# A change to a kernel

A Trainium2 kernel in raw Bass. Each change is traced through the code before it is run; then its result is given, and at the end why.

## The inputs

From the reference program:

~~~python
D_MODEL = 1024
BATCH = 1
SEQ = 512
DEPTH = 1
CHUNK = 64
D_RNN = 1024
RNN_BLOCKS = 16
RNN_BLOCK_DIM = D_RNN // RNN_BLOCKS
CONV_WIDTH = 4
LRU_C = 8.0
N_HEADS = 16
N_KV_HEADS = 4
HEAD_DIM = 64
D_ATTN = N_HEADS * HEAD_DIM
D_KV = N_KV_HEADS * HEAD_DIM
IDX_HEADS = 8
IDX_DIM = 64
TOPK_MAX = 256
D_FF = 4 * D_MODEL
N_BRANCHES = 2
EPS = 1e-6
SPLITS = (D_RNN, D_RNN, D_ATTN, D_KV, D_KV, IDX_HEADS * IDX_DIM, IDX_DIM, IDX_HEADS, N_BRANCHES * D_MODEL)
D_IN = D_RNN + D_RNN + D_ATTN + D_KV + D_KV + IDX_HEADS * IDX_DIM + IDX_DIM + IDX_HEADS + N_BRANCHES * D_MODEL
MEM_LEN = 256
GLA_HEADS = 4
GLA_DK = 64
GLA_DV = 128
GLA_RANK = 16
GLA_TAU = 16.0
GLA_CHUNK = 64
SWA_HEADS = 8
SWA_KV_HEADS = 2
SWA_DH = 64
WINDOW = 128
REL_BUCKETS = 32
REL_MAX_DIST = 128
CROSS_HEADS = 4
CROSS_DH = D_MODEL // CROSS_HEADS
D_FF_2 = 2816
CONV_WIDTH_2 = 3
GLA_KW = GLA_HEADS * GLA_DK
GLA_VW = GLA_HEADS * GLA_DV
SWA_QW = SWA_HEADS * SWA_DH
SWA_KVW = SWA_KV_HEADS * SWA_DH
def setup_inputs(seed=0):
    out = dict(first_inputs(seed))
    for name, value in second_inputs(seed + 1).items():
        if name != "x":
            out[name + "_2"] = value
    return out
def setup_inputs(seed=0):
    import zlib
    import numpy as np
    out = dict(_drawn_inputs(seed))
    spreads = {}
    factors = {'norm1_w': 3.591,
     'rg_ba': 8.0,
     'rg_bx': 8.0,
     'q_norm_w': 8.0,
     'k_norm_w': 8.0,
     'idx_k_norm_w': 6.307,
     'gate_b': 8.0,
     'norm2_w': 2.814,
     'norm_mix_2': 4.761,
     'b_alpha_2': 3.636,
     'gla_gain_2': 8.0,
     'sinks_2': 45.048,
     'norm_cross_2': 8.0,
     'norm_mem_2': 8.0,
     'norm_ffn_2': 15.76,
     'conv_b_2': 32.405,
     'norm_final_2': 8.076}
    for name, (base, spread) in spreads.items():
        noise = np.random.default_rng([zlib.crc32(name.encode()), seed]).standard_normal(out[name].shape)
        drawn = base * np.exp(spread * noise) if base else spread * noise
        out[name] = __import__('jax').numpy.asarray(drawn.astype(out[name].dtype))
    for name, factor in factors.items():
        out[name] = (out[name] * factor).astype(out[name].dtype)
    return out
~~~

## The kernel

This version passes the check below. Parts that the changes do not touch are left out, as marked.

~~~python
from contextlib import ExitStack
import numpy as np
import concourse.bass as bass
from concourse import mybir
F32 = mybir.dt.float32
F32R = mybir.dt.float32r
BF16 = mybir.dt.bfloat16
I32 = mybir.dt.int32
ALU = mybir.AluOpType
ACT = mybir.ActivationFunctionType
AX = mybir.AxisListType.X
ds = bass.ds
P = 128
T = 512
# ... lines 15 to 17 left out
MEM = 256
# ... lines 19 to 35 left out
J_MEM = 172
J_OC = 188
# ... lines 38 to 73 left out
def build(nc, w_all, x_t, mem_t, vecs, consts, sel_c, rg_w, consts2, row_table, out):
    with ExitStack() as ctx:
        def sb(name, shape, dt=F32):
            return ctx.enter_context(nc.sbuf_tensor(name, shape, dt))
        def sem(name):
            return ctx.enter_context(nc.semaphore(name))
# ... lines 80 to 82 left out
        a_hi = sb("a_hi", [P, KT, T], F32R)
        a_lo = sb("a_lo", [P, KT, T], F32R)
# ... lines 85 to 88 left out
        ident = cst[:, 0:P]
# ... lines 90 to 103 left out
        arena = sb("arena", [P, 38, T])
        x = arena[:, 30:38, :]
        def tiles(i, n=1):
            return arena[:, i:i + n, :]
# ... lines 108 to 122 left out
        gate = arena[:, 19, :]
# ... lines 124 to 128 left out
        rg = [arena[:, 0, :], arena[:, 1, :]]
        rc = [arena[:, 2, :], arena[:, 3, :]]
        rr = [arena[:, 4, :], arena[:, 5, :]]
        ri = [arena[:, 6, :], arena[:, 7, :]]
        ra = [arena[:, 36, :], arena[:, 37, :]]
        rt = [arena[:, 8, :], arena[:, 19, :]]
# ... lines 135 to 141 left out
        g_qd = tiles(19, 4)
        g_ki = tiles(23, 2)
        g_ke = tiles(25, 2).rearrange("p a b -> p (a b)").rearrange("p (t c) -> p t c", c=256)
        g_bc = tiles(27, 2)
        g_e = arena[:, 29, :]
        g_vt = [arena[:, i, :].rearrange("p (t c) -> p t c", c=P) for i in (27, 28, 29, 0)]
        g_st = flat(tiles(4, 4)).rearrange("p (a n c) -> p a n c", a=2, c=P)
        g_at = [arena[:, i, :] for i in (1, 2, 3, 12)]
        g_o = tiles(23, 4)
        s_kz = tiles(2, 2)
        s_vz = tiles(17, 2).rearrange("p g (t c) -> p g t c", c=P)
        s_bias = flat(tiles(4, 4)).rearrange("p (h c) -> p h c", c=256)
        s_toep = flat(tiles(19, 4)).rearrange("p (h c) -> p h c", c=256)
        s_p = [flat(tiles(i, 2)).rearrange("p (n c) -> p n c", c=256) for i in (19, 21)]
        s_pt = [flat(tiles(i, 2)).rearrange("p (n c) -> p n c", c=P) for i in (27, 0)]
        s_y = tiles(13, 4)
        row_sb = arena[:, 29, :]
        c_q = tiles(0, 8)
# ... lines 160 to 166 stand in the diff
        f_u = [flat(tiles(i, 2))[:, 0:PAD + T] for i in (0, 2)]
        f_c = [arena[:, 4, :], arena[:, 5, :]]
        f_s = arena[:, 6, :]
        f_h = arena[:, 7, :]
        o_out = tiles(8, 8)
        job_ps = [ctx.enter_context(nc.psum_tensor(f"job{i}", [P, T], F32)) for i in range(2)]
        s_ps = [ctx.enter_context(nc.psum_tensor(f"score{i}", [P, T], F32)) for i in range(3)]
        t_ps = [ctx.enter_context(nc.psum_tensor(f"turn{i}", [P, T], F32)) for i in range(2)]
        o_ps = ctx.enter_context(nc.psum_tensor("o", [P, T], F32))
        rnn_ps = ((s_ps[0], s_ps[1]), (s_ps[2], o_ps))
        sums = o_ps[:, 0:P].rearrange("p (t c) -> p t c", c=32)
        raw_landed = [sem(f"raw_landed{i}") for i in range(SLOTS)]
        x_landed = [sem(f"x_landed{i}") for i in range(4)]
        SEMS = {}
        def s(name):
            if name not in SEMS:
                SEMS[name] = sem(name)
            return SEMS[name]
# ... lines 185 to 192 left out
        def _(sp):
# ... lines 194 to 197 left out
            with sp.Fori(1, J_END // SLOTS) as i:
# ... lines 199 to 203 left out
        def _(pool):
            nc.gpsimd.memset(rbuf[:], 0.0).then_inc(s("zeroed"), 1)
            with pool.Fori(0, J_END // SLOTS) as i:
# ... lines 207 to 226 left out
        def _(pe):
            mm, tp = nc.tensor.matmul, nc.tensor.transpose
            def block_of(k, kts, hi, lo, n=T, last=7, pieces=False):
                sl, ps = k % SLOTS, job_ps[k % 2]
                for kt in kts:
# ... lines 232 to 234 left out
                    mm(ps[:, 0:n], w_hi[:, sl, c], hi[:, kt, 0:n], start=kt == 0, stop=False)
                    mm(ps[:, 0:n], w_hi[:, sl, c], lo[:, kt, 0:n], start=False, stop=False)
                    ins = mm(ps[:, 0:n], w_lo[:, sl, c], hi[:, kt, 0:n], start=False, stop=kt == last)
# ... lines 238 to 240 left out
            def open_job(k, m=0):
                if not early(k, m):
                    pe.wait_ge(s("lo_ready"), m * (4 * PIECES) + (k + 1) * PIECES)
                if not (isinstance(m, int) and k + 4 * m < 2):
                    pe.wait_ge(s("job_taken"), 4 * m + (k - 1))
            def job(k, hi, lo, m=0, n=T, last=7, tiles_ready=None):
                open_job(k, m)
                if tiles_ready is None:
                    block_of(k, range(last + 1), hi, lo, n, last, early(k, m)).then_inc(s("job_done"), 1)
                    return
                counts, base = tiles_ready
                for kt in range(last + 1):
                    pe.wait_ge(counts, base + kt + 1)
                    ins = block_of(k, [kt], hi, lo, n, last, early(k, m))
                ins.then_inc(s("job_done"), 1)
            def sum_stat(src, col, rhs):
                for t in range(QT):
                    ins = mm(sums[:, t, col:col + 2], src[:, t * P:t * P + P], rhs, start=True, stop=True)
                return ins
            def turn_stat(c):
                pe.wait_ge(s("st_inv"), c + 1)
                for t in range(QT):
                    ins = tp(s_ps[2][:, t * P:t * P + P], rbuf[:, t, :], ident)
                ins.then_inc(s("st_turn"), 1)
            def spread(t, ps):
                return mm(ps, sel[:, t, :], row[0:SEL_ROWS, :], start=True, stop=True)
# ... lines 267 to 269 left out
            def norm_spread(c, k=None, hi=None, lo=None, n=T):
# ... lines 271 to 277 left out
                spread(0, t_ps[0][:]).then_inc(s("norm_spread"), 1)
                if k is not None:
                    block_of(k, range(6, 8), hi, lo, n, 7, early(k, 0)).then_inc(s("job_done"), 1)
            job(J_IK, a_hi, a_lo, tiles_ready=(s("xlo_ready"), 0))
# ... lines 282 to 284 left out
            job(J_IQ + 1, a_hi, a_lo)
            pe.wait_ge(s("qk_sq"), 1)
            sum_stat(sq[:, 0], 0, halves).then_inc(s("st_sum"), 1)
            job(J_IQ + 2, a_hi, a_lo)
            turn_stat(1)
            for t in range(QT):
                ins = tp(t_ps[1][:, t * P:t * P + P], p1[:, 0, t * P:t * P + P], ident)
            ins.then_inc(s("iw_turned"), 1)
            pe.wait_ge(s("st_row"), 2)
            pe.wait_ge(s("rstd_ready"), 1)
            spread(0, t_ps[0][:]).then_inc(s("qk_spread"), 1)
            job(J_IQ + 3, a_hi, a_lo)
            job(J_K, a_hi, a_lo)
            job(J_K + 1, a_hi, a_lo)
            pe.wait_ge(s("ik_landed"), 16)
            pe.wait_ge(s("job_taken"), 5)
            for n in range(24):
# ... lines 302 to 304 left out
                mm(s_ps[n % 3][:, 0:P * (t + 1)], p1[:, J_IQ + h // 2, t * P:t * P + P],
                   ikz[:, h % 2, 0:P * (t + 1)], start=True, stop=True).then_inc(s("idx_mm"), 1)
            job(J_V, a_hi, a_lo)
            job(J_V + 1, a_hi, a_lo)
            pe.wait_ge(s("qk_sq"), 2)
            sum_stat(sq[:, 1], 0, halves).then_inc(s("qk_sum"), 1)
            with pe.Fori(0, 2) as i:
                for k in range(4):
                    job(J_Q + k, a_hi, a_lo, m=i)
                    pe.wait_ge(s("qk_sq"), 4 * i + (k + 3))
                    for t in range(QT):
                        ins = mm(o_ps[:, ds(i * 8 + (t * 32 + 2 * k + 2), 2)], sq[:, k % 2, t * P:t * P + P],
                                 halves, start=True, stop=True)
                    ins.then_inc(s("qk_sum"), 1)
            turn_v = [t_ps[0], t_ps[1]]
            pe.wait_ge(s("iw_ready"), 1)
            for c in range(2):
                for t in range(QT):
                    ins = tp(turn_v[c][:, t * P:t * P + P], p1[:, J_V + c, t * P:t * P + P], ident)
                ins.then_inc(s("v_turned"), 1)
            job(J_RNN, a_hi, a_lo)
            pe.wait_ge(s("qk_sq"), 11)
            sum_stat(sq[:, 0], 18, halves).then_inc(s("st_sum"), 1)
            job(J_RNN + 1, a_hi, a_lo)
# ... lines 329 to 331 left out
            for n in range(10):
                if n >= 4:
                    pe.wait_ge(s("qk_normed"), n - 3)
                spread(n, (t_ps + s_ps)[n % 4][:]).then_inc(s("qk_spread"), 1)
            def rnn_gates(u, i):
                pe.wait_ge(s("conv_done"), i * 2 + (u + 1))
                pe.wait_ge(s("rgw_landed"), (i + 1) * 16)
                for c in range(2):
                    ins = mm(rnn_ps[u][c][:], rgw[:, u, c * P:c * P + P], rc[u], start=True, stop=True)
                ins.then_inc(s("rnn_mm"), 1)
            def rnn_body(i, ahead):
                job(J_RNN + 2, a_hi, a_lo, m=i)
                job(J_RNN + 3, a_hi, a_lo, m=i)
                rnn_gates(0, i)
                if ahead:
                    job(J_RNN + 4, a_hi, a_lo, m=i)
                    rnn_gates(1, i)
                    job(J_RNN + 5, a_hi, a_lo, m=i)
            with pe.Fori(0, 3) as i:
# ... lines 351 to 353 left out
            def head(kvt, i, hh):
# ... lines 355 to 358 left out
                def scores(qt, ps):
                    w = P * (qt + 1)
                    mm(ps[:, 0:w], identb[:], keep[:, qt, 0:w], start=True, stop=False)
                    mm(ps[:, 0:w], q_now[:, u, qt * P:qt * P + P], kz[:, 2 * kvt + half, 0:w],
# ... lines 363 to 376 left out
                for kt in range(4):
                    ins = tp(t_ps[0][:, kt * P:kt * P + P], prob[:, 3, kt * P:kt * P + P], ident)
                ins.then_inc(s("att_turn"), 1)
                pe.wait_ge(s("att_prob"), m0 * 4 + (4 * n + 3))
                tp(t_ps[1][:, 0:P], prob[:, 0, 0:P], ident)
                for kt in range(2):
                    ins = tp(t_ps[1][:, P + kt * P:2 * P + kt * P], prob[:, 1, kt * P:kt * P + P], ident)
# ... lines 384 to 387 left out
                for kt in range(3):
                    ins = tp(t_ps[0][:, kt * P:kt * P + P], prob[:, 2, kt * P:kt * P + P], ident)
# ... lines 390 to 395 left out
                for kt in range(4):
                    ins = mm(o_ps[:, kt * P:T], vz[:, 2 * kvt + half, kt, :], prob_t[:, kt, kt * P:T],
# ... lines 398 to 403 left out
            for kvt in range(2):
                with pe.Fori(0, 2) as i:
                    for hh in range(4):
                        head(kvt, i, hh)
            def jobs8(k, hi, lo, m=0, tiles_ready=None, n=T, last=7):
                with pe.Fori(0, 2) as i:
                    for c in range(4):
                        job(k + c, hi, lo, m=i + m, n=n, last=last, tiles_ready=tiles_ready if c == 0 else None)
            jobs8(J_G1, a_hi, a_lo)
            jobs8(J_OA, b_hi, b_lo, tiles_ready=(s("ylo_ready"), 0))
            jobs8(J_OUT, a_hi, a_lo, tiles_ready=(s("mlo_ready"), 0))
            job(J_FF, b_hi, b_lo, tiles_ready=(s("xlo_ready"), 8))
            norm_stat(3, 1)
            norm_spread(3, J_FF + 1, b_hi, b_lo)
            for c in range(2, 8):
                job(J_FF + c, b_hi, b_lo)
            jobs8(J_FF + 8, a_hi, a_lo, tiles_ready=(s("flo_ready"), 0))
            with pe.Fori(1, 4) as g:
                with pe.Fori(0, 2) as i:
                    for c in range(4):
                        job(J_FF + c, b_hi, b_lo, m=g * 4 + i)
                with pe.Fori(0, 2) as i:
                    for c in range(4):
                        job(J_FF + 8 + c, a_hi, a_lo, m=g * 4 + i,
                            tiles_ready=(s("flo_ready"), g * 8) if c == 0 else None)
            def in2_jobs(first, n):
                for k in range(J_IN2 + first, J_IN2 + first + n):
                    job(k, b_hi, b_lo)
            job(J_IN2, b_hi, b_lo, tiles_ready=(s("xlo_ready"), 16))
# ... lines 433 to 436 left out
            pe.wait_ge(s("job_taken"), J_IN2 + 1)
            mm(s_ps[2][:, 0:384], rel_rows, bucket, start=True, stop=True).then_inc(s("rel_mm"), 1)
            for c in range(2):
                ins = mm(s_ps[c][:], w_alpha[:, c * P:c * P + P], in2[:, 12, :], start=True, stop=True)
            ins.then_inc(s("gla_z"), 1)
            in2_jobs(3, 7)
            pe.wait_ge(s("job_taken"), J_IN2 + 9)
            for h in range(4):
# ... lines 445 to 448 left out
                for t in range(QT):
                    ins = tp(t_ps[h % 2][:, t * P:t * P + P], in2[:, 4 + h, t * P:t * P + P], ident)
# ... lines 451 to 454 left out
            for c in range(2):
                for t in range(QT):
                    ins = tp(t_ps[c][:, t * P:t * P + P], in2[:, 2 + c, t * P:t * P + P], ident)
                ins.then_inc(s("gk_turned"), 1)
            def gla_products(h):
                for t in range(QT):
                    c = slice(t * P, t * P + P)
                    ins = mm((s_ps + s_ps)[h][:, c], g_ki[:, h // 2, c], g_qd[:, h, c], start=True, stop=True)
# ... lines 463 to 469 left out
            for n in range(7):
# ... lines 471 to 475 left out
                for h in range(4):
                    ins = mm(t_ps[n % 2][:, h * P:h * P + P], g_ke[r, n // 2, h // 2 * P:h // 2 * P + P],
# ... lines 478 to 481 left out
            for h in range(4):
# ... lines 483 to 488 left out
                for t in range(QT):
                    c = slice(t * P, t * P + P)
                    mm(ps[:, c], g_vt[h][:, t, :], g_at[h][:, c], start=t == 0, stop=False,
                       skip_group_check=True)
                for n in range(1, 8):
                    ins = mm(ps[:, 64 * n:64 * n + 64], g_st[:, h // 2, n, :], g_qd[:, h, 64 * n:64 * n + 64],
# ... lines 495 to 503 left out
            pe.wait_ge(s("job_taken"), J_OUT2)
            for t in range(QT):
                ins = tp(t_ps[0][:, t * P:t * P + P], in2[:, 18, t * P:t * P + P], ident)
            ins.then_inc(s("sv_turned"), 1)
            def bias_band(c):
                mm(t_ps[(c + 1) % 2][:], flip, s_toep[:, 2 * c:2 * c + 2, :], start=True, stop=True).then_inc(
                    s("bias_mm"), 1)
            def go_spread(h):
                spread(h, job_ps[h % 2][:]).then_inc(s("go_spread"), 1)
# ... lines 513 to 521 left out
            def swa_scores(n):
# ... lines 523 to 525 left out
                for b in range(QT):
                    k0 = max(b - 1, 0) * P
                    c0 = b % 2 * 256 + (P if b == 0 else 0)
                    ins = mm(banks[n % 2][b // 2][:, c0:b % 2 * 256 + 256], in2[:, 13 + t, b * P:b * P + P],
# ... lines 530 to 540 left out
            for n in range(8):
# ... lines 542 to 545 left out
                for c in range(2):
                    for b in (2 * c, 2 * c + 1):
                        for e in range(2):
                            if b == 0 and e == 0:
                                continue
                            ins = tp(t_ps[c][:, (b % 2 * 2 + e) * P:(b % 2 * 2 + e + 1) * P],
                                     s_p[n % 2][:, b, e * P:e * P + P], ident)
# ... lines 553 to 560 left out
                for b in range(QT):
                    for e in range(2):
                        if b == 0 and e == 0:
                            continue
                        ins = mm(job_ps[t % 2][:, b * P:b * P + P], s_vz[:, half, b - 1 + e, :],
                                 s_pt[n % 2][:, 2 * b + e, :], start=half == 0 and b == 0,
                                 stop=half == 1 and b == 3 and e == 1, skip_group_check=True)
                ins.then_inc(s("swa_pv"), 1)
            pe.wait_ge(s("swa_out"), 4)
            jobs8(J_OUT2, a_hi, a_lo, tiles_ready=(s("y2lo_ready"), 0))
            job(J_QC, b_hi, b_lo, tiles_ready=(s("xlo_ready"), 24))
            norm_stat(6, 3)
            norm_spread(6, J_QC + 1, b_hi, b_lo)
            for c in range(2, 8):
                job(J_QC + c, b_hi, b_lo)
            job(J_MEM, a_hi, a_lo, n=MEM, tiles_ready=(s("memlo_ready"), 0))
            pe.wait_ge(s("memacc_done"), 8)
            for e in range(2):
# ... lines 579 to 591 stand in the diff
                    for e in range(2):
                        ins = mm(banks[c % 2][q // 2][:, q % 2 * 256:q % 2 * 256 + 256],
# ... lines 594 to 630 stand in the diff
                    job(k, b_hi, b_lo, tiles_ready=(s("xlo_ready"), 32))
                    norm_stat(8, 4)
                    norm_spread(8, k + 1, b_hi, b_lo)
                    job(k + 2, b_hi, b_lo)
                    job(k + 3, b_hi, b_lo)
                with pe.Fori(1 if gi == 0 else 0, g // 2) as i:
                    for c in range(4):
                        job(k + c, b_hi, b_lo, m=i)
                k, done = k + 2 * g, done + g
                open_job(k)
                for kt in range(g - 2):
                    pe.wait_ge(s("hlo_ready"), done - g + kt + 1)
                    block_of(k, [kt], a_hi, a_lo, last=g - 1)
                open_job(k + 1)
                block_of(k + 1, range(g - 2), a_hi, a_lo, last=g - 1)
                for kt in (g - 2, g - 1):
                    pe.wait_ge(s("hlo_ready"), done - g + kt + 1)
                    ins = block_of(k, [kt], a_hi, a_lo, last=g - 1)
                ins.then_inc(s("job_done"), 1)
                block_of(k + 1, range(g - 2, g), a_hi, a_lo, last=g - 1).then_inc(s("job_done"), 1)
                for c in range(2, 8):
                    job(k + c, a_hi, a_lo, last=g - 1)
# ... lines 653 to 656 left out
        def _(act):
            fn = nc.scalar.activation
            def split(k, m=0):
                sl = k % SLOTS
                act.wait_ge(raw_landed[sl], 16 * m + 16 * (k // SLOTS + 1))
                if not (isinstance(m, int) and k + 4 * m < SLOTS):
                    act.wait_ge(s("job_done"), 4 * m + (k - 3))
                fn(w_hi[:, sl], raw[:, sl], ACT.Copy).then_inc(s("hi_ready"), 1)
# ... lines 665 to 667 left out
            def rows(c):
                act.wait_ge(s("st_turn"), c + 1)
                fn(row[:], s_ps[2][:], ACT.Copy).then_inc(s("st_row"), 1)
            def take_rstd(n, dst=None, w=T):
                act.wait_ge(s("norm_spread"), n)
                fn(rstd[:] if dst is None else dst, t_ps[0][:, 0:w], ACT.Copy).then_inc(s("rstd_ready"), 1)
# ... lines 674 to 677 left out
            def prep(n, f, name, hi):
                square_tile(n, f, x[:, f, :])
                fn(hi[:, f, :], x[:, f, :], ACT.Copy, scale=vcol(name, f)).then_inc(s("xhi_ready"), 1)
# ... lines 681 to 694 left out
            for f in range(8):
                act.wait_ge(x_landed[f // 2], 16)
                fn(a_hi[:, f, :], x[:, f, :], ACT.Copy, scale=vcol("norm1", f)).then_inc(s("xhi_ready"), 1)
# ... lines 698 to 708 left out
            act.wait_ge(s("job_taken"), 1)
# ... lines 710 to 715 left out
            fn(iw, t_ps[1][:].rearrange("p (t c) -> p t c", c=P)[:, :, 64:72], ACT.Copy,
# ... lines 717 to 722 left out
            for n in range(24):
# ... lines 724 to 728 left out
                if n == 12:
                    act.wait_ge(s("job_taken"), J_K + 1)
                    fn(sq[:, 1, :], p1[:, J_K, :], ACT.Square).then_inc(s("qk_sq"), 1)
            split(10)
            act.wait_ge(s("job_taken"), J_K + 2)
            fn(sq[:, 0, :], p1[:, J_K + 1, :], ACT.Square).then_inc(s("qk_sq"), 1)
            split(11)
            with act.Fori(0, 2) as i:
                for c in range(4):
                    split(J_Q + 3 + c, i)
                    act.wait_ge(s("job_taken"), i * 4 + (J_Q + c + 1))
# ... lines 740 to 742 left out
            for c in range(2):
                act.wait_ge(s("v_turned"), c + 1)
                v4 = t_ps[c][:].rearrange("p (t c) -> p t c", c=P)
                fn(vz[:, 2 * c, :, 0:64], v4[:, :, 0:64], ACT.Copy)
                fn(vz[:, 2 * c + 1, :, 64:128], v4[:, :, 64:128], ACT.Copy).then_inc(s("vz_ready"), 1)
# ... lines 748 to 751 left out
            def conv_head(u, i):
                act.wait_ge(s("job_taken"), i * 4 + (J_RNN + 2 * u + 1))
# ... lines 754 to 756 left out
            def gelu_square(u, i):
                act.wait_ge(s("job_taken"), i * 4 + (J_RNN + 2 * u + 2))
# ... lines 759 to 778 left out
            def rnn_pair(i, ahead):
# ... lines 780 to 799 left out
                for u in range(2):
                    act.wait_ge(s("rnn_y"), i * 2 + (u + 1))
                    fn(at(b_hi, i * 2 + u), rt[u], ACT.Copy).then_inc(s("rhi_ready"), 1)
            def q_copy(tile):
                for u in range(2):
                    fn(q_now[:, u, :], at(q_raw, tile + u), ACT.Copy).then_inc(s("q_copied"), 1)
            with act.Fori(0, 3) as i:
# ... lines 807 to 811 left out
            def two_pairs(kvt, i):
                for hh in range(4):
# ... lines 814 to 821 left out
                    for e, qt in enumerate((3, 2)):
# ... lines 823 to 825 left out
                        fn(prob_t[:, 0:qt + 1, qt * P:qt * P + P],
                           t_ps[0][:, 0:P * (qt + 1)].rearrange("p (k c) -> p k c", c=P),
                           ACT.Copy).then_inc(s("turn_act"), 1)
                    if half == 0:
                        act.wait_ge(s("job_taken"), i * 4 + (J_MIX + n + 1))
                        act.wait_ge(s("params_ready"), 1)
                        fn(gate, gate, ACT.Tanh, scale=0.5, bias=scol(48, f)).then_inc(s("gate_ready"), 1)
                    else:
                        act.wait_ge(s("att_pv"), i * 4 + (n + 2))
                        fn(at(arena, f + Y_ATT), o_ps[:], ACT.Copy).then_inc(s("att_out"), 1)
            with act.Fori(0, 2) as i:
# ... lines 837 to 844 left out
            with act.Fori(0, 2) as i:
                for c in range(4):
                    split(J_G1 + 3 + c, i)
                    fn(at(b_hi, i * 4 + c), at(y_att, i * 4 + c), ACT.Copy).then_inc(s("yhi_ready"), 1)
                    act.wait_ge(s("job_taken"), i * 4 + (J_G1 + c + 1))
                    fn(at(sg1, i * 4 + c), at(sg1, i * 4 + c), ACT.Tanh, scale=0.5,
                       bias=scol(56, i * 4 + c)).then_inc(s("sg_ready"), 1)
            with act.Fori(0, 2) as i:
                for c in range(4):
                    split(J_OA + 3 + c, i)
                    act.wait_ge(s("mix_ready"), i * 4 + (c + 1))
                    fn(at(a_hi, i * 4 + c), at(mix, i * 4 + c), ACT.Copy, scale=0.5).then_inc(s("mhi_ready"), 1)
            for f in range(8):
                split(J_OUT + 3 + f)
                act.wait_ge(s("job_taken"), J_OUT + f + 1)
                prep(1, f, "norm2", b_hi)
            def ff_hidden(c, g, i):
                n = g * 8 + i * 4 + (c + 1)
                act.wait_ge(s("job_taken"), g * 16 + i * 4 + (J_FF + c + 1))
# ... lines 864 to 874 left out
            with act.Fori(0, 2) as i:
                for c in range(4):
                    split(J_FF + 11 + c, i)
            with act.Fori(1, 3) as g:
                with act.Fori(0, 2) as i:
# ... lines 880 to 882 left out
                with act.Fori(0, 2) as i:
                    for c in range(4):
                        split(J_FF + 11 + c, g * 4 + i)
            with act.Fori(0, 2) as i:
# ... lines 887 to 890 left out
            for f in range(8):
                split(J_FF + 59 + f)
                act.wait_ge(s("job_taken"), J_FF + 57 + f)
# ... lines 894 to 902 left out
            fn(row_sb[:, 0:384], s_ps[2][:, 0:384], ACT.Copy).then_inc(s("rel_row"), 1)
# ... lines 904 to 932 left out
            for h in range(4):
# ... lines 934 to 936 left out
                fn(g_vt[h], t_ps[h % 2][:].rearrange("p (t c) -> p t c", c=P), ACT.Copy).then_inc(
                    s("gvt_ready"), 1)
            split(J_IN2 + 15)
            for c in range(2):
                act.wait_ge(s("gk_turned"), c + 1)
                fn(g_ke[:, :, c * P:c * P + P], t_ps[c][:].rearrange("p (t c) -> p t c", c=P),
                   ACT.Copy).then_inc(s("get_ready"), 1)
            for k in range(16, 20):
                split(J_IN2 + k)
                if k == 17:
                    act.wait_ge(s("job_taken"), J_IN2 + 13)
                    for h in range(4):
                        fn(in2[:, 8 + h, :], in2[:, 8 + h, :], ACT.Silu).then_inc(s("gr_silu"), 1)
            for h in range(4):
# ... lines 951 to 953 left out
                fn(g_o[:, h, :], (o_ps, s_ps[1])[h % 2][:], ACT.Copy).then_inc(s("go_ready"), 1)
# ... lines 955 to 964 left out
            def bias_copy(c):
                act.wait_ge(s("bias_mm"), c + 1)
                fn(s_bias[:, 2 * c:2 * c + 2, :], t_ps[(c + 1) % 2][:].rearrange("p (h c) -> p h c", c=256),
                   ACT.Copy).then_inc(s("bias_ready"), 1)
# ... lines 969 to 971 left out
            v4 = t_ps[0][:].rearrange("p (t c) -> p t c", c=P)
            fn(s_vz[:, 0, :, 0:64], v4[:, :, 0:64], ACT.Copy)
            fn(s_vz[:, 1, :, 64:128], v4[:, :, 64:128], ACT.Copy).then_inc(s("swa_values"), 1)
# ... lines 975 to 985 left out
            def swa_probabilities(n):
                half = n % 2
                act.wait_ge(s("swa_inv"), n + 1)
                for b in range(QT):
                    ins = fn(s_p[half][:, b, :], s_p[half][:, b, :], ACT.Copy, scale=w_inv[half][:, b:b + 1])
# ... lines 991 to 994 left out
            for n in range(8):
# ... lines 996 to 998 left out
                fn(s_pt[n % 2][:, 1:4, :], t_ps[0][:, P:T].rearrange("p (b c) -> p b c", c=P),
                   ACT.Copy).then_inc(s("swa_pt"), 1)
                act.wait_ge(s("swa_turn"), 2 * n + 2)
                fn(s_pt[n % 2][:, 4:8, :], t_ps[1][:].rearrange("p (b c) -> p b c", c=P),
                   ACT.Copy).then_inc(s("swa_pt"), 1)
# ... lines 1004 to 1007 left out
                if n % 2 == 1:
                    act.wait_ge(s("swa_pv"), n + 1)
                    fn(s_y[:, n // 2, :], job_ps[n // 2 % 2][:], ACT.Copy).then_inc(s("swa_out"), 1)
            act.wait_ge(s("swa_out"), 4)
            for f in range(8):
                fn(a_hi[:, f, :], g_o[:, f, :] if f < 4 else s_y[:, f - 4, :], ACT.Copy).then_inc(s("y2hi"), 1)
            for f in range(8):
                split(J_OUT2 + 3 + f)
                act.wait_ge(s("job_taken"), J_OUT2 + f + 1)
                prep(3, f, "cross", b_hi)
            act.wait_ge(s("y2lo_ready"), 8)
            act.dma_start(memx, mem_t.rearrange("k p t -> p k t")).then_inc(s("mem_landed"), 16)
            split(J_QC + 3)
            root(6)
            split(J_QC + 4)
            rows(6)
            take_rstd(4)
            act.wait_ge(s("mem_landed"), 16)
            act.wait_ge(s("acc_done"), 32)
            for f in range(8):
                if f < 6:
                    split(J_QC + 5 + f)
                if f >= 2:
                    act.wait_ge(s("memacc_done"), f - 1)
                fn(sq[:, f % 2, 0:MEM], memx[:, f, :], ACT.Square).then_inc(s("memsq"), 1)
                fn(a_hi[:, f, 0:MEM], memx[:, f, :], ACT.Copy, scale=vcol("mem", f)).then_inc(s("memhi"), 1)
            split(J_MEM + 3)
            root(7)
            split(J_MEM + 4)
            rows(7)
# ... lines 1038 to 1046 stand in the diff
                for q in range(QT):
                    fn(c_p[c % 2][:, q, :], bank2[c % 2][q // 2][:, q % 2 * 256:q % 2 * 256 + 256], ACT.Exp,
                       bias=w_max[c % 2][:, q:q + 1], scale=1 / 16,
                       accum_out=w_sum[c % 2][:, q:q + 1]).then_inc(s("cr_exp"), 1)
            def cross_probabilities(c):
                act.wait_ge(s("cr_inv"), c + 1)
# ... lines 1053 to 1076 stand in the diff
                prep(4, f, "ffn", b_hi)
            def ff2_pair(p, job0, i, f, m):
                for u in range(2):
                    act.wait_ge(s("job_taken"), i * 4 + (job0 + u + 1))
                    col = i * 2 + (22 * u + p)
                    fn(f_c[u], f_u[u][:, PAD:PAD + T], ACT.Identity, scale=vcol("conv_w2", col + 88),
                       bias=vcol("conv_b2", col)).then_inc(s("f_head"), 1)
                act.wait_ge(s("f_conv"), i * 4 + (2 * m + 1))
                fn(f_s, f_c[0], ACT.Silu).then_inc(s("f_silu"), 1)
                act.wait_ge(s("f_prod"), i * 2 + (m + 1))
                fn(at(a_hi, i * 2 + f), f_h, ACT.Copy).then_inc(s("hhi_ready"), 1)
            k, done = J_FF2, 0
            for gi, g in enumerate(FF2_GROUPS):
                if gi == 0:
                    split(k + 3)
                    root(8)
                    split(k + 4)
                    rows(8)
                    take_rstd(6)
# ... lines 1096 to 1099 left out
                with act.Fori(1 if gi == 0 else 0, g // 2) as i:
# ... lines 1101 to 1105 left out
                if gi < len(FF2_GROUPS) - 1:
                    with act.Fori(0, 2) as i:
                        for c in range(4):
                            split(k + 3 + c, i)
                else:
                    for f in range(8):
                        if k + 3 + f < J_END:
                            split(k + 3 + f)
                        act.wait_ge(s("job_taken"), k + f + 1)
# ... lines 1115 to 1124 left out
        def _(dve):
# ... lines 1126 to 1138 left out
            def take(k, dst, m=0, w=T, by=None):
                done(k, m)
                tt(dst, job_ps[k % 2][:, 0:w], rstd[:] if by is None else by, ALU.mult).then_inc(s("job_taken"), 1)
# ... lines 1142 to 1173 left out
            v.tensor_copy(identb[:], ident).then_inc(s("identb_ready"), 1)
# ... lines 1175 to 1189 left out
            dve.wait_ge(s("rstd_ready"), 1)
            take(J_IK, p1[:, 0, :])
            take(J_IQ, p1[:, 1, :])
            take(J_IQ + 1, p1[:, 2, :])
            inverse(1, [(rbuf[:, :, 0:2], sums[:, :, 0:2], 1.0 / 64, EPS)])
            take(J_IQ + 2, p1[:, 3, :])
            dve.wait_ge(s("qk_spread"), 1)
            dve.wait_ge(s("job_taken"), 1)
            settle()
            stt(ikz[0:64, 0, :], p1[0:64, 0, :], vcol("ikn")[0:64], t_ps[0][0:64, :]).then_inc(s("ik_normed"), 1)
            for k in (J_IQ + 3, J_K, J_K + 1):
                take(k, p1[:, k, :])
# ... lines 1202 to 1216 left out
            for k in (J_V, J_V + 1):
                take(k, p1[:, k, :])
            for c in range(8):
# ... lines 1220 to 1227 left out
                take(J_Q + c, p1[:, J_Q + c, :])
# ... lines 1229 to 1240 left out
            for n in range(10):
                dve.wait_ge(s("qk_spread"), n + 2)
                ps = (t_ps + s_ps)[n % 4]
# ... lines 1244 to 1258 left out
            def rnn_pair(i, ahead):
                dve.wait_ge(s("job_taken"), i * 4 + (J_RNN + 1))
                conv_tail(0, i)
                take(J_RNN + 2, rx[1][:, PAD:PAD + T], m=i)
                take(J_RNN + 3, rg[1], m=i)
                dve.wait_ge(s("job_taken"), i * 4 + (J_RNN + 4))
# ... lines 1265 to 1271 left out
                if ahead:
                    take(J_RNN + 4, rx[0][:, PAD:PAD + T], m=i)
# ... lines 1274 to 1283 left out
                if ahead:
                    take(J_RNN + 5, rg[0], m=i)
# ... lines 1286 to 1303 left out
            take(J_RNN, rx[0][:, PAD:PAD + T])
            take(J_RNN + 1, rg[0])
            with dve.Fori(0, 3) as i:
# ... lines 1307 to 1311 left out
            for kvt in range(2):
                with dve.Fori(0, 2) as i:
                    began = st.enter(i, 20)
                    for hh in range(4):
# ... lines 1316 to 1340 left out
                        did(v.tensor_copy(prob_t[:, 0, 0:P], t_ps[1][:, 0:P]))
                        v.tensor_copy(prob_t[:, 0:2, P:2 * P], t_ps[1][:, P:3 * P].rearrange(
                            "p (k c) -> p k c", c=P)).then_inc(s("turn_dve"), 1)
                        if half == 0:
                            take(J_MIX + n, gate, m=i)
                        else:
                            done(J_MIX + n, i)
                            dve.wait_ge(s("gate_ready"), i * 2 + (kvt * 4 + hh // 2 + 1))
                            stt(at(mix, f), gate, 1.0, job_ps[(J_MIX + n) % 2][:], ALU.add,
                                ALU.mult).then_inc(s("job_taken"), 1)
                    st.leave(began, 2, 20, 0)
            with dve.Fori(0, 2) as i:
                for c in range(4):
                    take(J_G1 + c, at(sg1, i * 4 + c), m=i)
# ... lines 1355 to 1357 left out
            with dve.Fori(0, 2) as i:
                began = st.enter(i, 0)
                for c in range(4):
# ... lines 1361 to 1364 left out
                    stt(at(sg1, f), at(sg1, f), 1.0, job_ps[(J_OA + c) % 2][:], ALU.add, ALU.mult).then_inc(
                        s("job_taken"), 1)
                    dve.wait_ge(s("job_taken"), i * 4 + (J_OA + c + 1))
# ... lines 1368 to 1372 left out
            def add_to_x(k, f):
                done(k)
                tt(x[:, f, :], x[:, f, :], job_ps[k % 2][:], ALU.add).then_inc(s("job_taken"), 1)
                dve.wait_ge(s("job_taken"), k + 1)
# ... lines 1377 to 1380 left out
            def ff_hidden(c, g, i):
# ... lines 1382 to 1386 left out
                stt(act_t[:, c % 2, :], job_ps[k % 2][:], 0.0, rstd[:], ALU.max, ALU.mult).then_inc(
                    s("job_taken"), 1)
# ... lines 1389 to 1391 left out
            def ff_down(c, g, i):
                done(J_FF + 8 + c, g * 4 + i)
                xf = at(x, i * 4 + c)
                tt(xf, xf, job_ps[(J_FF + c) % 2][:], ALU.add).then_inc(s("job_taken"), 1)
            norm_inverse(3)
            dve.wait_ge(s("rstd_ready"), 2)
            for c in range(8):
                ff_hidden(c % 4, 0, c // 4)
            with dve.Fori(0, 2) as i:
                for c in range(4):
                    ff_down(c, 0, i)
            with dve.Fori(1, 3) as g:
                with dve.Fori(0, 2) as i:
                    for c in range(4):
                        ff_hidden(c, g, i)
                with dve.Fori(0, 2) as i:
                    for c in range(4):
                        ff_down(c, g, i)
            with dve.Fori(0, 2) as i:
# ... lines 1411 to 1416 left out
            dve.wait_ge(s("rstd_ready"), 3)
            def take_in2(first, n=1):
                for k in range(first, first + n):
                    take(J_IN2 + k, in2[:, in2_tile[k], :])
# ... lines 1421 to 1477 left out
            for n in range(7):
# ... lines 1479 to 1484 left out
                for h in range(4):
                    r = slice(64 * (h % 2), 64 * (h % 2) + 64)
                    new, add = g_st[r, h // 2, n + 1, :], t_ps[n % 2][r, h * P:h * P + P]
# ... lines 1488 to 1504 left out
            def go_norm(h):
                dve.wait_ge(s("go_spread"), h + 1)
                did(stt(g_o[:, h, :], g_o[:, h, :], vcol("gla"), job_ps[h % 2][:]))
# ... lines 1508 to 1550 left out
                dve.wait_ge(s("y2hi"), f + 1)
                tt(a_lo[:, f, :], g_o[:, f, :] if f < 4 else s_y[:, f - 4, :], a_hi[:, f, :].bitcast(F32),
                   ALU.subtract).then_inc(s("y2lo_ready"), 1)
            for f in range(8):
                add_to_x(J_OUT2 + f, f)
                prep(3, f, "cross", b_hi, b_lo)
            norm_inverse(6)
            dve.wait_ge(s("rstd_ready"), 4)
            for f in range(8):
                take(J_QC + f, c_q[:, f, :])
                dve.wait_ge(s("memsq"), f + 1)
                if f == 0:
                    v.tensor_copy(acc[:, 0:MEM], sq[:, 0, 0:MEM]).then_inc(s("memacc_done"), 1)
                else:
                    dve.wait_ge(s("memacc_done"), f)
                    tt(acc[:, 0:MEM], acc[:, 0:MEM], sq[:, f % 2, 0:MEM], ALU.add).then_inc(s("memacc_done"), 1)
                dve.wait_ge(s("memhi"), f + 1)
                stt(a_lo[:, f, 0:MEM], memx[:, f, :], vcol("mem", f), a_hi[:, f, 0:MEM].bitcast(F32), ALU.mult,
# ... lines 1569 to 1578 stand in the diff
                    did(v.tensor_reduce(w_max[c % 2][:, 2 * b:2 * b + 2],
                                        banks[c % 2][b][:].rearrange("p (q c) -> p q c", c=MEM), AX, ALU.max))
                settle()
                ts(w_max[c % 2], w_max[c % 2], -1.0 / 16).then_inc(s("cr_max"), 1)
# ... lines 1583 to 1600 stand in the diff
            for u in range(2):
                did(v.memset(f_u[u][:, 0:PAD], 0.0))
            norm_inverse(8)
            dve.wait_ge(s("rstd_ready"), 6)
            def ff2_pair(p, job0, i, f, m):
                for u in range(2):
                    take(job0 + u, f_u[u][:, PAD:PAD + T], m=i)
                    dve.wait_ge(s("job_taken"), i * 4 + (job0 + u + 1))
                    for j in range(2):
                        dve.wait_ge(s("f_head"), i * 4 + (2 * m + u + 1)) if j == 0 else settle()
                        ins = stt(f_c[u], f_u[u][:, PAD - 2 + j:PAD - 2 + j + T],
                                  vcol("conv_w2", i * 2 + (44 * j + 22 * u + p)), f_c[u], ALU.mult, ALU.add)
                        if j == 0:
                            did(ins)
                    ins.then_inc(s("f_conv"), 1)
                dve.wait_ge(s("f_silu"), i * 2 + (m + 1))
                dve.wait_ge(s("f_conv"), i * 4 + (2 * m + 2))
                tt(f_h, f_s, f_c[1], ALU.mult).then_inc(s("f_prod"), 1)
# ... lines 1619 to 1623 left out
            for gi, g in enumerate(FF2_GROUPS):
# ... lines 1625 to 1627 left out
                first = 1 if gi == 0 else 0
                with dve.Fori(first, g // 2) as i:
                    began = st.enter(i - first if first else i, 4)
                    for pp in range(2):
                        ff2_pair(before + pp, k + 2 * pp, i, pp, before + pp)
                    st.leave(began, g // 2 - first, 4, 0)
                k, before = k + 2 * g, before + g
                if gi < len(FF2_GROUPS) - 1:
                    with dve.Fori(0, 2) as i:
                        for c in range(4):
                            done(k + c, i)
                            xf = at(x, i * 4 + c)
                            tt(xf, xf, job_ps[(k + c) % 2][:], ALU.add).then_inc(s("job_taken"), 1)
# ... lines 1641 to 1646 left out
            dve.wait_ge(s("rstd_ready"), 7)
# ... lines 1648 to 1658 left out
def layout(i):
# ... lines 1660 to 1709 left out
    first = (p < 64) + 0 * np.arange(64)
    consts = np.concatenate([(p == c), first * UNSEEN, first * MASKED, p < 64, p >= 64, np.ones((P, 2)),
# ... lines 1712 to 1729 left out
    return {
        "w_all": w_all, "x_t": i["x"][0].T.reshape(KT, P, T), "mem_t": i["mem_2"][0].T.reshape(KT, P, MEM),
# ... lines 1732 to 1746 left out
~~~

## The check

Each version is built for the chip and then run in the instruction-level simulator with its race detector on. The run must end, and the outputs must be finite and agree with the reference within bounds. A version can fail by a data race, a semaphore race, a deadlock, NaN or inf, wrong values, a read of memory that it has not written, or a refusal by the build. The simulator fills memory that was never written with NaN and refuses most reads of bytes that still belong to an earlier tile.

## Change 1, to the kernel above

~~~diff
--- before.py
+++ after.py
@@ -160,7 +160,7 @@
         c_k = flat(tiles(8, 4)).rearrange("p (k c) -> p k c", c=MEM)
         c_v = flat(tiles(12, 4)).rearrange("p (e c) -> p e c", c=D)
         c_p = [flat(tiles(i, 2)).rearrange("p (n c) -> p n c", c=MEM) for i in (22, 24)]
-        c_pt = [tiles(20, 2), tiles(26, 2)]
+        c_pt = [[arena[:, i, :] for i in pair] for pair in ((20, 21), (26, 27), (16, 17), (18, 29))]
         c_vt = flat(tiles(16, 4)).rearrange("p (k c) -> p k c", c=MEM)
         memx = flat(tiles(20, 4)).rearrange("p (k c) -> p k c", c=MEM)
         rstd_m = arena[:, 28, 0:MEM]
@@ -579,13 +579,8 @@
                 ins = mm(sums[:, e, 0:2], acc[:, e * P:e * P + P], ones2, start=True, stop=True)
             ins.then_inc(s("st_sum"), 1)
             norm_spread(7, J_MEM + 1, a_hi, a_lo, MEM)
-            job(J_MEM + 2, a_hi, a_lo, n=MEM)
-            job(J_MEM + 3, a_hi, a_lo, n=MEM)
-            with pe.Fori(0, 3) as i:
-                for c in range(4):
-                    job(J_MEM + 4 + c, a_hi, a_lo, m=i, n=MEM)
-            pe.wait_ge(s("job_taken"), J_OC)
             def cross_scores(c):
+                pe.wait_ge(s("job_taken"), J_MEM + 2 * c + 2)
                 if c >= 2:
                     pe.wait_ge(s("cr_exp"), 4 * (c - 1))
                 for q in range(QT):
@@ -594,37 +589,70 @@
                                  c_q[:, 2 * c + e, q * P:q * P + P], c_k[:, 2 * c + e, :],
                                  start=e == 0, stop=e == 1)
                 ins.then_inc(s("cr_mm"), 1)
-            cross_scores(0)
-            cross_scores(1)
-            for c in range(4):
+            def turn_values(c):
+                pe.wait_ge(s("job_taken"), J_MEM + 8 + 2 * c + 2)
+                if c >= 1:
+                    pe.wait_ge(s("cr_pt"), 2 * min(c + 1, 4))
+                for kk in range(2):
+                    for e in range(2):
+                        ins = tp(t_ps[0][:, (e * 2 + kk) * P:(e * 2 + kk + 1) * P],
+                                 c_vt[:, 2 * c + kk, e * P:e * P + P], ident)
+                ins.then_inc(s("cv_turned"), 1)
+            def turn_probabilities(c):
+                pe.wait_ge(s("cr_prob"), c + 1)
+                pe.wait_ge(s("rstd_ready"), 5)
+                if c >= 1:
+                    pe.wait_ge(s("cr_pt"), 2 * c)
                 if c >= 2:
                     pe.wait_ge(s("cv_ready"), c - 1)
-                for kk in range(2):
-                    for e in range(2):
-                        ins = tp(t_ps[c % 2][:, (e * 2 + kk) * P:(e * 2 + kk + 1) * P],
-                                 c_vt[:, 2 * c + kk, e * P:e * P + P], ident)
-                ins.then_inc(s("cv_turned"), 1)
-            pe.wait_ge(s("cv_ready"), 4)
-            for c in range(4):
-                pe.wait_ge(s("cr_prob"), c + 1)
-                if c >= 1:
-                    pe.wait_ge(s("cr_pt"), 2 * c)
                 for e in range(2):
                     for q in range(QT):
                         ins = tp(t_ps[e][:, q * P:q * P + P], c_p[c % 2][:, q, e * P:e * P + P], ident)
                     ins.then_inc(s("cr_turn"), 1)
-                if c < 2:
-                    cross_scores(c + 2)
-                pe.wait_ge(s("cr_pt"), 2 * c + 2)
+            def cross_values(c):
+                pe.wait_ge(s("cv_ready"), c + 1)
                 for k in range(2):
                     if c >= 1:
                         pe.wait_ge(s("clo_ready"), 2 * c + k - 1)
+                    else:
+                        pe.wait_ge(s("job_taken"), J_OC - 1 + k)
                     for e in range(2):
-                        ins = mm(job_ps[k][:], c_v[:, e, (2 * c + k) * P:(2 * c + k + 1) * P], c_pt[c % 2][:, e, :],
+                        ins = mm(job_ps[k][:], c_v[:, e, (2 * c + k) * P:(2 * c + k + 1) * P], c_pt[c][e],
                                  start=e == 0, stop=e == 1)
                     ins.then_inc(s("cr_pv"), 1)
-            pe.wait_ge(s("clo_ready"), 8)
-            jobs8(J_OC, a_hi, a_lo)
+            for k in (2, 3):
+                job(J_MEM + k, a_hi, a_lo, n=MEM)
+            cross_scores(0)
+            for k in (4, 5):
+                job(J_MEM + k, a_hi, a_lo, n=MEM)
+            cross_scores(1)
+            for k in (6, 7, 8):
+                job(J_MEM + k, a_hi, a_lo, n=MEM)
+            turn_probabilities(0)
+            job(J_MEM + 9, a_hi, a_lo, n=MEM)
+            cross_scores(2)
+            job(J_MEM + 10, a_hi, a_lo, n=MEM)
+            turn_probabilities(1)
+            job(J_MEM + 11, a_hi, a_lo, n=MEM)
+            turn_values(0)
+            cross_scores(3)
+            job(J_MEM + 12, a_hi, a_lo, n=MEM)
+            turn_probabilities(2)
+            job(J_MEM + 13, a_hi, a_lo, n=MEM)
+            turn_values(1)
+            job(J_MEM + 14, a_hi, a_lo, n=MEM)
+            turn_probabilities(3)
+            job(J_MEM + 15, a_hi, a_lo, n=MEM)
+            turn_values(2)
+            cross_values(0)
+            pe.wait_ge(s("cv_ready"), 3)
+            turn_values(3)
+            for c in (1, 2, 3):
+                cross_values(c)
+            pe.wait_ge(s("clo_ready"), 7)
+            job(J_OC, a_hi, a_lo, tiles_ready=(s("clo_ready"), 0))
+            for c in range(1, 8):
+                job(J_OC + c, a_hi, a_lo)
             k, done = J_FF2, 0
             for gi, g in enumerate(FF2_GROUPS):
                 if gi == 0:
@@ -1038,9 +1066,6 @@
             take_rstd(5, rstd_m, MEM)
             split(J_MEM + 5)
             split(J_MEM + 6)
-            with act.Fori(0, 3) as i:
-                for c in range(4):
-                    split(J_MEM + 7 + c, i)
             bank2 = ((s_ps[0], s_ps[1]), (s_ps[2], o_ps))
             def cross_exp(c):
                 act.wait_ge(s("cr_max"), c + 1)
@@ -1053,24 +1078,51 @@
                 for q in range(QT):
                     ins = fn(c_p[c % 2][:, q, :], c_p[c % 2][:, q, :], ACT.Copy, scale=w_inv[c % 2][:, q:q + 1])
                 ins.then_inc(s("cr_prob"), 1)
-            cross_exp(0)
-            for c in range(4):
-                act.wait_ge(s("cv_turned"), c + 1)
-                fn(c_v[:, :, 2 * c * P:(2 * c + 2) * P], t_ps[c % 2][:].rearrange("p (e c) -> p e c", c=2 * P),
-                   ACT.Copy).then_inc(s("cv_ready"), 1)
-            cross_probabilities(0)
-            cross_exp(1)
-            for c in range(4):
+            def take_turned(c):
                 for e in range(2):
                     act.wait_ge(s("cr_turn"), 2 * c + e + 1)
-                    fn(c_pt[c % 2][:, e, :], t_ps[e][:], ACT.Copy).then_inc(s("cr_pt"), 1)
-                if c < 3:
-                    cross_probabilities(c + 1)
-                if c < 2:
-                    cross_exp(c + 2)
+                    if c == 2 and e == 0:
+                        act.wait_ge(s("cv_turned"), 2)
+                    fn(c_pt[c][e], t_ps[e][:], ACT.Copy).then_inc(s("cr_pt"), 1)
+            def take_values(c):
+                act.wait_ge(s("cv_turned"), c + 1)
+                fn(c_v[:, :, 2 * c * P:(2 * c + 2) * P], t_ps[0][:].rearrange("p (e c) -> p e c", c=2 * P),
+                   ACT.Copy).then_inc(s("cv_ready"), 1)
+            def high_values(c):
                 for k in range(2):
                     act.wait_ge(s("cr_pv"), 2 * c + k + 1)
                     fn(a_hi[:, 2 * c + k, :], job_ps[k][:], ACT.Copy).then_inc(s("chi_ready"), 1)
+            split(J_MEM + 7)
+            split(J_MEM + 8)
+            cross_exp(0)
+            split(J_MEM + 9)
+            cross_probabilities(0)
+            split(J_MEM + 10)
+            split(J_MEM + 11)
+            cross_exp(1)
+            split(J_MEM + 12)
+            take_turned(0)
+            cross_probabilities(1)
+            split(J_MEM + 13)
+            cross_exp(2)
+            split(J_MEM + 14)
+            take_turned(1)
+            cross_probabilities(2)
+            take_values(0)
+            split(J_MEM + 15)
+            cross_exp(3)
+            split(J_MEM + 16)
+            take_turned(2)
+            cross_probabilities(3)
+            split(J_MEM + 17)
+            take_values(1)
+            split(J_MEM + 18)
+            take_turned(3)
+            take_values(2)
+            high_values(0)
+            take_values(3)
+            for c in (1, 2, 3):
+                high_values(c)
             for f in range(8):
                 split(J_OC + 3 + f)
                 act.wait_ge(s("job_taken"), J_OC + f + 1)
@@ -1569,10 +1621,6 @@
                     ALU.subtract).then_inc(s("memlo_ready"), 1)
             inverse(7, [(rbuf[:, 0:2, 0:2], sums[:, 0:2, 0:2], 1.0 / D, EPS)])
             dve.wait_ge(s("rstd_ready"), 5)
-            for f in range(8):
-                take(J_MEM + f, c_k[:, f, :], w=MEM, by=rstd_m)
-            for f in range(8):
-                take(J_MEM + 8 + f, c_vt[:, f, :], w=MEM, by=rstd_m)
             def cross_max(c):
                 dve.wait_ge(s("cr_mm"), c + 1)
                 for b in range(2):
@@ -1583,18 +1631,34 @@
             def cross_inverse(c):
                 dve.wait_ge(s("cr_exp"), 4 * c + 4)
                 v.reciprocal(w_inv[c % 2], w_sum[c % 2]).then_inc(s("cr_inv"), 1)
-            cross_max(0)
-            cross_inverse(0)
-            cross_max(1)
-            for c in range(4):
-                if c < 3:
-                    cross_inverse(c + 1)
-                if c < 2:
-                    cross_max(c + 2)
+            def take_keys(first, n):
+                for f in range(first, first + n):
+                    take(J_MEM + f, c_k[:, f, :], w=MEM, by=rstd_m)
+            def take_values(first, n):
+                for f in range(first, first + n):
+                    take(J_MEM + 8 + f, c_vt[:, f, :], w=MEM, by=rstd_m)
+            def low_values(c):
                 for k in range(2):
                     dve.wait_ge(s("chi_ready"), 2 * c + k + 1)
                     tt(a_lo[:, 2 * c + k, :], job_ps[k][:], a_hi[:, 2 * c + k, :].bitcast(F32),
                        ALU.subtract).then_inc(s("clo_ready"), 1)
+            take_keys(0, 5)
+            cross_max(0)
+            take_keys(5, 2)
+            cross_inverse(0)
+            cross_max(1)
+            take_keys(7, 1)
+            take_values(0, 2)
+            cross_inverse(1)
+            cross_max(2)
+            take_values(2, 2)
+            cross_inverse(2)
+            cross_max(3)
+            take_values(4, 2)
+            cross_inverse(3)
+            take_values(6, 2)
+            for c in range(4):
+                low_values(c)
             for f in range(8):
                 add_to_x(J_OC + f, f)
                 prep(4, f, "ffn", b_hi, b_lo)
~~~

### Trace

Step 1. The hunks in diff order.
- Views: `c_pt` goes from two pairs to four: tiles (20,21), (26,27), (16,17), (18,29).
- PE: the `Fori` over the memory jobs is unrolled, and `pe.wait_ge(s("job_taken"), J_OC)` is replaced by a per-head wait in `cross_scores`.
- PE: `turn_values` always uses `t_ps[0]`; `turn_probabilities` uses `t_ps[0]` and `t_ps[1]`; `cross_values` uses `job_ps`; `J_OC` gets `tiles_ready` on `clo_ready`.
- ACT: splits 7 to 18 are interleaved with `cross_exp`, `cross_probabilities`, `take_turned` and `take_values`; `high_values` comes after split 18.
- DVE: the key and value takes are interleaved with `cross_max` and `cross_inverse`; `low_values` comes last.

Step 2. Do the jobs and splits keep their counts? ACT had splits `J_MEM+7` to `+18` in the loop of 3 × 4, and the new list prints 7, 8, 9, 10, 11, 12, 13, 14, 15, 16, 17, 18. PE prints jobs 2 to 15. DVE takes keys 5+2+1 and values 2+2+2+2, which is 16. `J_OC` = 188 = `J_MEM+16`. All counts agree.

Step 3. Can the interleaving lock up? Offsets here are from `J_MEM`.
- `split(8)` needs job 4 done. PE runs jobs 4 and 5 right after `cross_scores(0)`, and DVE's `take_keys(0, 5)` needs jobs up to 4.
- `cross_max(1)` needs `cr_mm` 2, issued before job 6. `cross_inverse(0)` needs `cr_exp` 4, and ACT reaches `cross_exp(0)` after split 8.
- `cross_probabilities(1)` needs `cr_inv` 2, after `take_values(0, 2)`, which needs jobs 8 and 9. Job 9 follows `turn_probabilities(0)`, which needs `cr_prob` 1 only.
- `cross_exp(2)` needs `cross_scores(2)`, which PE issues before `turn_probabilities(1)`.
- Split 16 needs job 12 done, and job 12's weights were split earlier. `take_turned(2)` needs `cv_turned` 2. PE reaches `turn_values(1)` with `cr_pt` 4 and `job_taken` +12, both available.
- `turn_values(2)` needs `cr_pt` 6, and `turn_values(3)` needs `cr_pt` 8 and `cv_ready` 3. ACT supplies both before its `take_values(3)`.

No cycle appears in the printed waits.

Step 4. Score banks. `cross_scores(2)` reuses `s_ps[0]` and `s_ps[1]` after `cr_exp` 4, and `cross_scores(3)` reuses `s_ps[2]` and `o_ps` after `cr_exp` 8. Reads of `c_k` for head `c` follow `job_taken` +2c+2, which covers keys 2c and 2c+1. The first use of `o_ps` sits behind `inverse(7, ...)`, which precedes the keys' takes on DVE. These are closed.

Step 5. The turning banks. The PE order of `t_ps[0]` writers is P0, P1, V0, P2, V1, P3, V2, V3 (P = probabilities, V = values). Each needs the ACT copy of the one before it. P1 waits for `cr_pt` 2, which covers P0.

V0 follows P1. Its lines are `pe.wait_ge(s("job_taken"), J_MEM + 8 + 2 * c + 2)` and, only for `c >= 1`, a wait on `cr_pt`. For c = 0 the sole wait is `job_taken` +10. P1's bank 0 is released only when `take_turned(1)` raises `cr_pt` to 3. Does anything else supply that order?

Step 6. Candidates between P1 and V0 on PE are job 11's opening waits. These are `job_taken` +10 and the pieces of `lo_ready` for job 11.
- `job_taken` +10 is DVE finishing `take_values(0, 2)`. DVE is then behind `cross_max(1)` and has not even begun `cross_inverse(1)`.
- Weight 11 comes from `split(J_MEM + 11)`, which ACT issues before `cross_exp(1)`, long before `take_turned(1)`.

ACT's path after `cross_probabilities(1)` is split 13, `cross_exp(2)`, split 14, then `take_turned(1)`. PE needs only `cr_prob` 2 for P1, then job 11, then V0. Neither side waits for the other. V0 writes `t_ps[0]` while `fn(c_pt[c][e], t_ps[e][:], ACT.Copy)` for c = 1, e = 0 may be reading it or may not have started. This is an unordered write and read of one PSUM bank. The Trainium skill's PSUM page says that a TensorE write and a ScalarE read on one bank and quadrant at once collide, and that the hardware does not arbitrate.

Step 7. Do the later waits share the slip? The printed wait is `cr_pt` 2(c+1).
- V1 follows P2 and waits for `cr_pt` 4, while the copy of P2 bank 0 gives 5. `take_turned(2)` itself waits for `cv_turned` 2, the completion of V1, before copying `t_ps[0]`. So on every schedule `c_pt[2][0]` receives the turned values of pair 1 and not the probabilities. That read is ordered after V1, so by itself it gives wrong values and no race.
- V2 follows P3 and waits for `cr_pt` 6, while the copy of P3 bank 0 gives 7. This is unordered again.
- V3 waits for `cr_pt` 8 and PE has waited for `cv_ready` 3: closed.
- P2 waits for `cv_ready` 1 and P3 for `cv_ready` 2, so V0 and V1 are copied out before those overwrites.

Step 8. The new `c_pt` tiles against `c_vt`, tiles 16 to 19, two 256-wide rows per tile. Pair 2 sits on tiles 16 and 17, rows 0 to 3, and the `cv_turned` 2 wait covers V0 and V1. Pair 3 starts on tile 18, rows 4 and 5, which V2 reads. `take_turned(3)` waits only for `cr_turn` 7 and 8, and PE issues V2 after P3. ACT may write tile 18 before or during V2's read of `c_vt[:, 4]` and `c_vt[:, 5]`. This is another unordered pair, in SBUF.

Step 9. The remaining reads. `cross_values(0)` waits for `cv_ready` 1, which ACT raises after `take_turned(1)`, so `c_pt[0]` is written. Later heads stand behind `cv_ready` 3, after `take_turned(3)`. Its `job_ps` reuse waits for `job_taken` `J_OC-1+k`. `a_hi` tiles 0 and 1 are overwritten only after `cr_pv`, which is behind job 15 in PE order, and the PSUM and TensorE pages keep matmuls in program order. `J_OC` waits for `clo_ready` 7 for `job_ps[0]` and reaches 8 at its last tile before `job_ps[1]` is reused. These are closed.

Step 10. Weighing. The run should not lock up before these places. The first fault in program order is the unguarded V0 write into `t_ps[0]` against ACT's copy of P1, which has no ordering chain on any schedule. The certain overwrite of P2 by V1 comes later and would show only in the compared outputs. The SBUF overlap on tile 18 is later still. The forecast is that the race detector reports a data race on `t_ps[0]`, with wrong values as the second possibility.

Verdict before the run: it fails with a data race (chance of passing: 2 in 100).

### Result

The version failed with a data race.

~~~text
PsumBankConflict: PSUM bank conflict (core 0): PE WRITE(turn0) and the earlier Activation READ(turn0) both use PSUM bank 5, partitions 0-31, and nothing orders them: the earlier instruction is Activation instruction #792 and engine PE is only synchronized with Activation instructions through #785.
Prior Instruction I-7852 : ACT Activation wait:S[cr_turn]>=3 out=[dt.float32@arena_set+13312:[[19456, 128], [1, 512]]] in=[dt.float32@turn0_set:[[512, 128], [1, 512]], 0, 1, 0] func=ActivationFunctionType.Copy  update:S[cr_pt]++1
Current Instruction I-4376 :  PE Matmult wait:S[job_taken]>=182 out=[dt.float32@turn0_set:[[512, 128], [1, 128]]] in=[dt.float32@cst_set:[[516, 128], [1, 128]], dt.float32@arena_set+8192:[[19456, 128], [1, 128]]] start_tensor_calc=True stop_tensor_calc=True is_transpose=True tile_size=(128, 128) tile_position=(0, 0) 
~~~

## Trying a fix

Step 6 found this pair: the PE write of `turn0` waiting for `job_taken` 182 is V0, and Activation's read raising `cr_pt` is P1's copy (`cr_turn` 3). V1 and V2 share step 7's slip. Waiting correctly at V1 would lock against `cv_turned` 2, so that wait has to go, and step 8's pairs are moved out of `c_vt`; `c_q` tiles 0 to 3 are finished.

~~~diff
--- before.py
+++ after.py
@@ -161,5 +161,5 @@
         c_v = flat(tiles(12, 4)).rearrange("p (e c) -> p e c", c=D)
         c_p = [flat(tiles(i, 2)).rearrange("p (n c) -> p n c", c=MEM) for i in (22, 24)]
-        c_pt = [[arena[:, i, :] for i in pair] for pair in ((20, 21), (26, 27), (16, 17), (18, 29))]
+        c_pt = [[arena[:, i, :] for i in pair] for pair in ((20, 21), (26, 27), (0, 1), (2, 3))]
         c_vt = flat(tiles(16, 4)).rearrange("p (k c) -> p k c", c=MEM)
         memx = flat(tiles(20, 4)).rearrange("p (k c) -> p k c", c=MEM)
@@ -592,6 +592,5 @@
             def turn_values(c):
                 pe.wait_ge(s("job_taken"), J_MEM + 8 + 2 * c + 2)
-                if c >= 1:
-                    pe.wait_ge(s("cr_pt"), 2 * min(c + 1, 4))
+                pe.wait_ge(s("cr_pt"), 2 * min(c + 2, 4))
                 for kk in range(2):
                     for e in range(2):
@@ -1082,6 +1081,4 @@
                 for e in range(2):
                     act.wait_ge(s("cr_turn"), 2 * c + e + 1)
-                    if c == 2 and e == 0:
-                        act.wait_ge(s("cv_turned"), 2)
                     fn(c_pt[c][e], t_ps[e][:], ACT.Copy).then_inc(s("cr_pt"), 1)
             def take_values(c):
~~~

V0 to V3 now wait for `cr_pt` 4, 6, 8 and 8, so every probability copy precedes the overwrite of `t_ps[0]`. `take_turned(2)` no longer needs V1, so the new wait closes no cycle. Tiles 0 to 3 were last read by `cross_scores(0)` and `cross_scores(1)`, before `cr_turn` 5; `f_u` reuses them after the `J_OC` jobs. The remaining risk is a use or wait in left-out lines, or another fault hidden so far. Chance of passing: 88 in 100.

The patched version passed the check.

The check passed, so the run bears out the three edits together. It shows neither the new waits nor the tile move alone, and the patched version was not run on a chip. The patch cures the fault and keeps the interleaving. Waits for `cr_pt` 3, 5 and 7 would cover the `t_ps[0]` copies. The values 4, 6 and 8 also wait for the `t_ps[1]` copies and give up that overlap.

## Why change 1 failed

The deciding rule, from the message and the Trainium skill's PSUM page, is that two engines on one bank and quadrant need an order. Before the change, `pe.wait_ge(s("cv_ready"), 4)` kept every turning of values and its copy ahead of the first turning of probabilities.

A chip could be harmed: colliding reads mostly return wrong data. Even without overlap in time, a late copy would take values for probabilities.

The trace in hindsight. Steps 5 and 6 decided it, and named the exact pair in the message. One detail of step 3 is false: `turn_probabilities(0)` "needs `cr_prob` 1 only". It also has `pe.wait_ge(s("rstd_ready"), 5)`; the absence of a cycle is unaffected. Step 6 has a like slip: PE "needs only `cr_prob` 2 for P1", yet P1 also waits for `rstd_ready` 5 and `cr_pt` 2. ACT raises both before `cr_prob` 2, so the conclusion stands.

Three further faults were named: V1 overwriting P2 before its copy, V2 unordered against the copy of P3 from `t_ps[0]`, and `take_turned(3)` writing tile 18 against V2's read. All three follow from the code, but no run showed any of them, since the check stopped first. The patched version has none of them. The unseen lines that raise `lo_ready` were not shown to order ACT's copy, and the message confirms that nothing does.

To carry over. When two kinds of transposes are interleaved through one PSUM bank, list the bank's writers in PE order and check that each, the first trip included, is ordered after the copy of the writer just before it, by a wait for the value which that copy raises or by another wait that implies it. When such a wait is raised, check that the copying engine does not itself wait on the writer being held.
